# A change to a kernel

A Trainium2 kernel in Tile. Each change is traced through the code before it is run; then its result is given, and at the end why.

## The inputs

From the reference program:

~~~python
D_MODEL = 1024
BATCH = 1
SEQ = 1024
DEPTH = 1
DEC_BATCH = 8
DEC_SEQ = 1
PAST_LEN = 8192
PAGE_SIZE = 128
LRU_WIDTH = D_MODEL
LRU_BLOCKS = 16
LRU_BLOCK = LRU_WIDTH // LRU_BLOCKS
CONV_W = 4
LRU_C = 8.0
N_HEADS = 16
N_KV = 4
HEAD_DIM = D_MODEL // N_HEADS
GROUP = N_HEADS // N_KV
WINDOW = 128
Q_W = N_HEADS * HEAD_DIM
KV_W = N_KV * HEAD_DIM
N_MEM = 256
N_XHEADS = 4
XHEAD_DIM = D_MODEL // N_XHEADS
XW = N_XHEADS * XHEAD_DIM
N_BRANCH = 3
D_FF = -(-8 * D_MODEL // (3 * 256)) * 256
LN_EPS = 1e-5
ALPHA = (2 * DEPTH) ** 0.25
BETA = (8 * DEPTH) ** -0.25
COL_WIDTHS = (LRU_WIDTH, LRU_WIDTH, Q_W, KV_W, KV_W, XW, N_BRANCH * D_MODEL)
SPLIT_IDX = [int(c) for c in np.cumsum(COL_WIDTHS)[:-1]]
IN_COLS = int(sum(COL_WIDTHS))
kernel_name = "hybrid_rglru_swa_memxattn_decode_step"
_drawn_inputs = setup_inputs
def setup_inputs(seed: int = 0) -> dict:
    key = jax.random.key(seed)
    ks = iter(jax.random.split(key, 40))
    nrm = lambda shape, s=1.0: jax.random.normal(next(ks), shape, jnp.float32) * s
    L = DEPTH
    a_init = jax.random.uniform(next(ks), (L, LRU_WIDTH), jnp.float32, 0.9, 0.999)
    return {
        "x_prompt": nrm((BATCH, SEQ, D_MODEL)),
        "x_sample": nrm((DEC_BATCH, DEC_SEQ, D_MODEL)),
        "state_conv": nrm((L, DEC_BATCH, CONV_W - 1, LRU_WIDTH)),
        "state_h": nrm((L, DEC_BATCH, LRU_WIDTH)),
        "cache_win_k": nrm((L, DEC_BATCH, WINDOW, N_KV, HEAD_DIM)),
        "cache_win_v": nrm((L, DEC_BATCH, WINDOW, N_KV, HEAD_DIM)),
        "cache_mem_k": nrm((L, DEC_BATCH, N_MEM, N_XHEADS, XHEAD_DIM)),
        "cache_mem_v": nrm((L, DEC_BATCH, N_MEM, N_XHEADS, XHEAD_DIM)),
        "mem_prompt": nrm((BATCH, N_MEM, D_MODEL)),
        "w_mem_kv": nrm((L, D_MODEL, 2 * XW), D_MODEL ** -0.5),
        "w_in": nrm((L, D_MODEL, IN_COLS), D_MODEL ** -0.5),
        "b_gates": nrm((L, N_BRANCH, D_MODEL), 0.02),
        "conv_w": nrm((L, CONV_W, LRU_WIDTH), CONV_W ** -0.5),
        "conv_b": nrm((L, LRU_WIDTH), 0.02),
        "lru_wa": nrm((L, LRU_BLOCKS, LRU_BLOCK, LRU_BLOCK), LRU_BLOCK ** -0.5),
        "lru_ba": nrm((L, LRU_WIDTH), 0.02),
        "lru_wx": nrm((L, LRU_BLOCKS, LRU_BLOCK, LRU_BLOCK), LRU_BLOCK ** -0.5),
        "lru_bx": nrm((L, LRU_WIDTH), 0.02),
        "lru_lambda": jnp.log(a_init) - jnp.log1p(-a_init),
        "sinks": nrm((L, N_HEADS), 0.5),
        "w_branch": nrm((L, N_BRANCH, D_MODEL, D_MODEL), D_MODEL ** -0.5),
        "w_out": nrm((L, D_MODEL, D_MODEL), BETA * D_MODEL ** -0.5),
        "ln1_g": 1.0 + nrm((L, D_MODEL), 0.02),
        "ln1_b": nrm((L, D_MODEL), 0.02),
        "w_gate_up": nrm((L, D_MODEL, 2 * D_FF), D_MODEL ** -0.5),
        "w_down": nrm((L, D_FF, D_MODEL), BETA * D_FF ** -0.5),
        "ln2_g": 1.0 + nrm((L, D_MODEL), 0.02),
        "ln2_b": nrm((L, D_MODEL), 0.02),
    }
def setup_inputs(seed=0):
    import zlib
    import numpy as np
    out = dict(_drawn_inputs(seed))
    spreads = {}
    factors = {'b_gates': 37.608,
     'lru_ba': 8.0,
     'lru_bx': 7.369,
     'sinks': 30.685,
     'ln1_g': 2.716,
     'ln1_b': 2.797,
     'ln2_g': 7.88,
     'ln2_b': 8.752}
    for name, (base, spread) in spreads.items():
        noise = np.random.default_rng([zlib.crc32(name.encode()), seed]).standard_normal(out[name].shape)
        drawn = base * np.exp(spread * noise) if base else spread * noise
        out[name] = __import__('jax').numpy.asarray(drawn.astype(out[name].dtype))
    for name, factor in factors.items():
        out[name] = (out[name] * factor).astype(out[name].dtype)
    return out
~~~

## The kernel

This version passes the check below. Parts that the changes do not touch are left out, as marked.

~~~python
import math
from contextlib import ExitStack
import concourse.bass as bass
import concourse.tile as tile
from concourse import mybir
F32 = mybir.dt.float32
F32R = mybir.dt.float32r
AF = mybir.ActivationFunctionType
ALU = mybir.AluOpType
AX = mybir.AxisListType
PSUM = bass.MemoryType.PSUM
DRAM = bass.MemoryType.DRAM
P = 128
D = 1024
KT = D // P
TP = 1024
NB = 8
T = TP + NB
CH = ((0, 384), (384, 384), (768, 264))
NM = 256
NF = 22
FPARTS = ((0, 8), (8, 7), (15, 7))
NORM_AT = (0, 3)
BANKS = {"mm": 3, "s": 2, "t": 2, "o": 1}
DEC_VALUES = ((), (), (), (0,1), (2,), (3,), (4, 5), (6, 7))
YR_AFTER = ((2,), (3,), (4,), (5,), (6,), (), (), (7,))
ALPHA = 2.0 ** 0.25
LN_EPS = 1e-5
NEG = -1.0e30
GELU_C = math.sqrt(2.0 / math.pi)
GELU_A = math.sqrt(0.044715)
V_BG, V_CW, V_CB, V_BA, V_BX, V_LAM = 0, 24, 56, 64, 72, 80
V_G1, V_B1, V_G2, V_B2, V_SNK, V_SNKD, V_EPS, V_N = 88, 96, 104, 112, 120, 136, 137, 138
class Builder:
    def __init__(self, ctx, tc, io):
        self.nc = tc.nc
        self.tc = tc
        self.io = io
        self.ctx = ctx
    def slot(self, kind, c, name, n=None):
        return self.slots.tile([P, n or CH[c][1]], F32R, tag=f"{kind}{c}", name=name)
    def bank(self, tag, name):
        return self.psum.tile([P, 512], F32, tag=tag, name=name, bufs=BANKS[tag])
    def split(self, hi, lo, src):
        ins = self.nc.scalar.copy(hi, src).ins
        self.nc.vector.tensor_sub(lo, src, hi.bitcast(F32))
        return ins
    def split_scaled(self, hi, lo, src, scale):
        nc = self.nc
        nc.scalar.mul(hi, src, scale)
        nc.vector.scalar_tensor_tensor(lo, src, scale, hi.bitcast(F32), op0=ALU.mult, op1=ALU.subtract)
    def raw(self, src, n, name):
        r = self.wpool.tile([P, D], F32, tag="wraw", name=name, bufs=self.wb[0])
        self.last_load = self.nc.sync.dma_start(r[:, :n], src).ins
        return r
    def weights(self, src, n, name):
        raw = self.raw(src, n, f"{name}_r")
        hi = self.wpool.tile([P, D], F32R, tag="whi", name=f"{name}_h", bufs=self.wb[1])
        lo = self.wpool.tile([P, D], F32R, tag="wlo", name=f"{name}_l", bufs=self.wb[2])
        self.last_split = self.split(hi[:, :n], lo[:, :n], raw[:, :n])
        return hi, lo
    def mm3(self, ps, terms):
        nc = self.nc
        last = len(terms) - 1
        for i, ((sh, sl), (mh, ml)) in enumerate(terms):
            nc.tensor.matmul(ps, sh, mh, start=i == 0, stop=False)
            nc.tensor.matmul(ps, sh, ml, start=False, stop=False)
            self.last_mm = nc.tensor.matmul(ps, sl, mh, start=False, stop=i == last).ins
    def mm_tile(self, w, act, c, name, tag="mm", nk=KT):
        n = CH[c][1]
        ps = self.bank(tag, name)
        self.mm3(ps[:, :n], [
            ((w[0][:, k * P:(k + 1) * P], w[1][:, k * P:(k + 1) * P]), act[k][c]) for k in range(nk)
        ])
        return ps[:, :n]
    def load_branch(self, src, name):
        nc = self.nc
        act = [[None] * 3 for _ in range(KT)]
        for c, (t0, n) in enumerate(CH):
            for k in range(KT):
                hi, lo = self.slot("H", c, f"{name}h{k}_{c}"), self.slot("L", c, f"{name}l{k}_{c}")
                nc.sync.dma_start(lo.bitcast(F32), src[:, k, t0:t0 + n])
                self.split(hi, lo, lo.bitcast(F32))
                act[k][c] = (hi, lo)
        return act
    def setup(self):
        nc, ctx, tc, io = self.nc, self.ctx, self.tc, self.io
        self.cst = ctx.enter_context(tc.tile_pool(name="cst", bufs=1))
        self.slots = ctx.enter_context(tc.tile_pool(name="slots", bufs=16))
        self.wpool = ctx.enter_context(tc.tile_pool(name="wpool", bufs=3))
        self.wb = (2, 3, 2)
        self.psum = ctx.enter_context(tc.tile_pool(name="psum", bufs=1, space=PSUM))
        self.dram = ctx.enter_context(tc.tile_pool(name="scr", bufs=1, space=DRAM))
        self.ident = self.cst.tile([P, P], F32, name="ident")
        self.mask = self.cst.tile([P, 256], F32, name="mask")
        self.ones = self.cst.tile([P, P], F32R, name="ones")
        self.vec = self.cst.tile([P, V_N], F32, name="vec")
        nc.vector.memset(self.ones.bitcast(F32), 1.0 / D)
    def load_consts(self):
        nc, io = self.nc, self.io
        nc.sync.dma_start(self.vec, io["vec"])
        nc.sync.dma_start(self.ident, io["cst"][:, 0:P])
        nc.sync.dma_start(self.mask, io["cst"][:, P:P + 256])
    def load_x(self, c):
        t0, n = CH[c]
        for k in range(0, KT, 2):
            raw = self.ph.tile([P, TP], F32, tag="cq", name=f"xr{k}_{c}", bufs=6)[:, :2 * n]
            raw = raw.rearrange("p (k t) -> p k t", k=2)
            self.x_loaded = self.nc.sync.dma_start(raw, self.io["xT"][:, k:k + 2, t0:t0 + n]).ins
            for j in range(2):
                hi, lo = self.slot("H", c, f"xh{k + j}_{c}"), self.slot("L", c, f"xl{k + j}_{c}")
                self.split(hi, lo, raw[:, j, :])
                self.x[k + j][c] = (hi, lo)
    def load_mem(self):
        nc, io = self.nc, self.io
        self.memx = []
        for k in range(KT):
            hi, lo = self.slot("H", 0, f"memh{k}", NM), self.slot("L", 0, f"meml{k}", NM)
            if k % 4 == 0:
                raw = self.raw(io["memT"][:, k * NM:(k + 4) * NM], 4 * NM, f"mem{k}")
            self.split(hi, lo, raw[:, (k % 4) * NM:(k % 4 + 1) * NM])
            self.memx.append((hi, lo))
    def mem_kv(self, h):
        nc, io = self.nc, self.io
        mk, mv = [], []
        for m in (2 * h, 2 * h + 1):
            w = self.weights(io["wmk"][m], D, f"wmk{m}")
            ps = self.bank("mm", f"mk{m}")[:, :NM]
            self.mm3(ps, [
                ((w[0][:, k * P:(k + 1) * P], w[1][:, k * P:(k + 1) * P]), self.memx[k]) for k in range(KT)
            ])
            raw = self.sm.tile([P, 256], F32, tag="kvraw", name=f"mkr{m}", bufs=1)
            nc.scalar.copy(raw, ps)
            nc.sync.dma_start(io["o_pmk"][:, m, :], raw)
            hi, lo = self.slot("H", 1, f"mkh{m}", NM), self.slot("L", 1, f"mkl{m}", NM)
            self.split(hi, lo, raw)
            mk.append((hi, lo))
        w = [self.weights(io["wmv"][2 * h + j], D, f"wmv{h}_{j}") for j in range(2)]
        for tt in range(2):
            ps = self.bank("mm", f"mv{h}_{tt}")[:, :256]
            self.mm3(ps, [
                ((self.memx[k][0][:, tt * P:(tt + 1) * P], self.memx[k][1][:, tt * P:(tt + 1) * P]),
                 (w[k // 4][0][:, (k % 4) * 256:(k % 4 + 1) * 256],
                  w[k // 4][1][:, (k % 4) * 256:(k % 4 + 1) * 256])) for k in range(KT)
            ])
            raw = self.sm.tile([P, 256], F32, tag="kvraw", name=f"mvr{h}_{tt}", bufs=1)
            nc.scalar.copy(raw, ps)
            nc.sync.dma_start(io["o_pmv"][:, tt, h * 256:(h + 1) * 256], raw)
            hi, lo = self.slot("H", 2, f"mvh{h}_{tt}", 256), self.slot("L", 2, f"mvl{h}_{tt}", 256)
            self.split(hi, lo, raw)
            mv.append((hi, lo))
        return mk, mv
    def dec_query(self, ps, qd, m, scale):
        self.nc.scalar.mul(qd[:, m * NB:(m + 1) * NB], ps[:, 256:264], scale)
    def mem_query(self, w, q, m, c):
        t0, n = CH[c]
        ps = self.mm_tile(w, self.x, c, f"xq{m}_{c}")
        n = min(n, TP - t0)
        self.split_scaled(q[0][:, t0:t0 + n], q[1][:, t0:t0 + n], ps[:, :n], 1.0 / 16.0)
        if c == 2:
            self.dec_query(ps, self.qdc, m, 1.0 / 16.0)
    def mem_query_tiles(self, m):
        return tuple(self.ph.tile([P, TP], F32R, tag="cq", name=f"cq{e}{m}", bufs=6) for e in "hl")
    def mem_head(self, h, q, mk, mv):
        nc = self.nc
        for half in range(2):
            pt = [self.bank("t", f"cpt{h}_{half}_{kk}") for kk in range(2)]
            for pr in range(2):
                s = self.bank("s", f"cs{h}_{half}_{pr}")
                for u in range(2):
                    qt = half * 4 + pr * 2 + u
                    self.mm3(s[:, u * 256:(u + 1) * 256], [
                        ((q[j][0][:, qt * P:(qt + 1) * P], q[j][1][:, qt * P:(qt + 1) * P]), mk[j]) for j in range(2)
                    ])
                st = self.sm.tile([P, 8], F32, tag="cst", name=f"cst{h}_{half}_{pr}", bufs=4)
                p = self.ph.tile([P, 512], F32, tag="p", name=f"cp{h}_{half}_{pr}", bufs=3)
                nc.vector.tensor_reduce(st[:, 0:2], s.rearrange("p (a b) -> p a b", b=256), axis=AX.X,
                                        op=ALU.max, negate=True)
                for u in range(2):
                    nc.scalar.activation(p[:, u * 256:(u + 1) * 256], s[:, u * 256:(u + 1) * 256], AF.Exp,
# ... lines 181 to 185 left out
                for u in range(2):
                    for kk in range(2):
                        nc.tensor.transpose(pt[kk][:, (pr * 2 + u) * P:(pr * 2 + u + 1) * P],
                                            p[:, u * 256 + kk * P:u * 256 + (kk + 1) * P], self.ident)
            pp = []
            for kk in range(2):
                hi = self.ph.tile([P, 512], F32R, tag="pt", name=f"cph{h}_{half}_{kk}", bufs=4)
                lo = self.ph.tile([P, 512], F32R, tag="pt", name=f"cpl{h}_{half}_{kk}", bufs=4)
                self.split(hi, lo, pt[kk])
                pp.append((hi, lo))
            for j in range(2):
                o = self.bank("o", f"co{h}_{half}_{j}")
                self.mm3(o, [((mv[kk][0][:, j * P:(j + 1) * P], mv[kk][1][:, j * P:(j + 1) * P]), pp[kk])
                             for kk in range(2)])
                ob = self.ph.tile([P, 512], F32, tag="ob", name=f"cob{h}_{half}_{j}", bufs=2)
                nc.scalar.copy(ob, o)
                nc.sync.dma_start(self.scr["c"][:, 2 * h + j, half * 512:(half + 1) * 512], ob)
    def mem_attention(self):
        nc, io = self.nc, self.io
        self.qdc = self.cst.tile([P, KT * NB], F32, name="qdc")
# ... lines 206 to 232 left out
    def win_kv(self):
        nc, io = self.nc, self.io
        self.kd = self.cst.tile([P, 2 * NB], F32, name="kd")
        self.vd = self.cst.tile([NB, 256], F32, name="vd")
        self.vs = []
        w = [self.weights(io["wv"][j], D, f"wv{j}") for j in range(2)]
        for blk in range(9):
            c, off = min(blk // 3, 2), (blk - 3 * min(blk // 3, 2)) * P
            nt = P if blk < 8 else NB
            ps = self.bank("mm", f"v{blk}")[:nt, :256]
            self.mm3(ps, [
                ((self.x[k][c][0][:, off:off + nt], self.x[k][c][1][:, off:off + nt]),
# ... lines 245 to 250 left out
            if blk == 7:
                vraw = self.sm.tile([P, 256], F32, tag="kvraw", name="pwv", bufs=1)
# ... lines 253 to 255 left out
            for half in range(2):
                kind = "H" if blk % 2 == 0 else "L"
                v = self.slots.tile([P, 256], F32R, tag=f"{kind}{half}", name=f"vs{blk}_{half}")
# ... lines 259 to 265 left out
    def win_keys(self, m):
        nc, io = self.nc, self.io
        w = self.weights(io["win"][24 + m], D, f"wk{m}")
        kk = [[self.ph.tile([P, TP], F32R, tag="ks", name=f"ks{m}_{g}_{e}", bufs=5) for e in range(2)]
              for g in range(2)]
        for c, (t0, n) in enumerate(CH):
# ... lines 272 to 280 left out
            if c == 2:
                nc.scalar.copy(self.kd[:, m * NB:(m + 1) * NB], ps[:, 256:264])
                kraw = self.sm.tile([P, P], F32, tag="kvraw", name=f"pwk{m}", bufs=1)
# ... lines 284 to 292 left out
        for c, (t0, n) in enumerate(CH):
# ... lines 294 to 304 left out
    def win_block(self, kv, q, b):
        nc, io = self.nc, self.io
        c, off = min(b // 3, 2), (b - 3 * min(b // 3, 2)) * P
# ... lines 308 to 313 left out
        st = self.sm.tile([P, 24], F32, tag="bst", name=f"bst{kv}_{b}", bufs=4)
        p = self.ph.tile([P, 1024], F32, tag="p", name=f"bp{kv}_{b}", bufs=3)
# ... lines 316 to 342 left out
        for kk in range(nk):
# ... lines 344 to 346 left out
            hi = self.ph.tile([P, 512], F32R, tag="pt", name=f"bph{kv}_{b}_{kk}", bufs=4)
            lo = self.ph.tile([P, 512], F32R, tag="pt", name=f"bpl{kv}_{b}_{kk}", bufs=4)
# ... lines 349 to 352 left out
        for i in range(2):
            ob = self.slots.tile([64, 256], F32, tag="L2", name=f"bob{kv}_{b}_{i}")
# ... lines 355 to 359 left out
    def win_attention(self):
        self.qds = self.cst.tile([P, KT * NB], F32, name="qds")
# ... lines 362 to 376 left out
    def lru_consts(self):
        nc = self.nc
        lam = self.vec[:, V_LAM:V_LAM + KT]
        w = self.cst.tile([P, 8 * KT], F32, name="lruc")
# ... lines 381 to 383 left out
        self.hbg = self.cst.tile([P, 24], F32, name="hbg")
# ... lines 385 to 401 left out
        self.sp4n = self.cst.tile([P, KT], F32, name="sp4n")
        nc.vector.tensor_scalar_mul(self.sp4n, t, -4.0)
    def lru_gelu(self, m):
        nc = self.nc
        w = self.weights(self.io["win"][8 + m], D, f"wyr{m}")
        if m < KT - 1:
            self.ge[m] = [self.slots.tile([P, n], F32, tag=f"H{c}", name=f"ge{m}_{c}") for c, (_, n) in enumerate(CH)]
        else:
            g = self.ph.tile([P, T], F32, tag="xc", name=f"ge{m}", bufs=2)
# ... lines 411 to 418 left out
    def lru_conv(self, m):
        nc, io, ph, vec = self.nc, self.io, self.ph, self.vec
        col = lambda base: vec[:, base + m:base + m + 1]
        big = lambda tag, nm, bufs, dt=F32: ph.tile([P, T], dt, tag=tag, name=f"{nm}{m}", bufs=bufs)
        wx = self.weights(io["win"][m], D, f"wxr{m}")
        wgh = ph.tile([P, 256], F32R, tag="wgh", name=f"wgh{m}", bufs=2)
        wgl = ph.tile([P, 256], F32R, tag="wgl", name=f"wgl{m}", bufs=2)
        self.split(wgh, wgl, self.raw(io["wlru"][m], 256, f"wg{m}")[:, :256])
        xr = ph.tile([P, 3 + T], F32, tag="xr", name=f"xr{m}", bufs=2)
        nc.gpsimd.memset(xr[:, 0:3], 0.0)
        for c, (t0, n) in enumerate(CH):
# ... lines 430 to 446 left out
    def lru_chain(self, m, xc, wgh, wgl, xch, xcl):
        nc, io, ph, vec = self.nc, self.io, self.ph, self.vec
        big = lambda tag, nm, bufs, dt=F32: ph.tile([P, T], dt, tag=tag, name=f"{nm}{m}", bufs=bufs)
# ... lines 450 to 458 left out
        th, sq = big("xt", "th", 2), big("xt", "sq", 2)
# ... lines 460 to 464 left out
        nc.vector.scalar_tensor_tensor(sq, a, 1.0, sq, op0=ALU.add, op1=ALU.mult)
        nc.gpsimd.tensor_scalar(a, th, -1.0, 1.0, op0=ALU.mult, op1=ALU.add)
        nc.vector.scalar_tensor_tensor(ti, ti, 0.5, sq, op0=ALU.mult, op1=ALU.mult)
# ... lines 468 to 473 left out
    def lru_out(self, m, hs):
        row = []
        for c, (t0, n) in enumerate(CH):
            g = hs[:, t0:t0 + n]
            self.nc.vector.scalar_tensor_tensor(g, g, 0.5, self.ge[m][c], op0=ALU.mult, op1=ALU.mult)
            hi, lo = self.slot("H", c, f"ah{m}_{c}"), self.slot("L", c, f"al{m}_{c}")
            self.split(hi, lo, g)
            row.append((hi, lo))
        return row
    def lru(self):
        nc, io = self.nc, self.io
        self.scv = self.cst.tile([P, KT, 3, NB], F32, name="scv")
        self.scvo = self.cst.tile([P, KT, 3, NB], F32, name="scvo")
        self.sh = self.cst.tile([P, KT, NB], F32, name="sh")
        self.sho = self.cst.tile([P, KT, NB], F32, name="sho")
        self.pconv = self.cst.tile([P, KT, 3], F32, name="pconv")
        self.pho = self.cst.tile([P, KT], F32, name="pho")
# ... lines 491 to 507 left out
    def dec_rows(self, qd, m0, dr, name):
        nc = self.nc
        rows = self.sm.tile([NB, 256], F32, tag="drow", name=f"drow_{name}{m0}", bufs=1)
        ps = self.bank("t", f"drt_{name}{m0}")
        for i in range(2):
            nc.tensor.transpose(ps[:NB, i * P:(i + 1) * P], qd[:, (m0 + i) * NB:(m0 + i + 1) * NB], self.ident)
        nc.scalar.copy(rows, ps[:NB, :256])
        nc.sync.dma_start(dr, rows)
    def dec_mem(self, h):
        nc, io, ph = self.nc, self.io, self.dp
        qr = self.dram.tile([NB, 256], F32, name=f"dcq{h}")
        self.dec_rows(self.qdc, 2 * h, qr, "c")
        sc = ph.tile([P, 2, NB], F32, tag="dsc", name=f"dcs{h}", bufs=1)
        for b in range(NB):
            if b % 2 == 0:
                qb = ph.tile([P, 512], F32, tag="dq", name=f"dcq{b}_{h}", bufs=2)
                nc.sync.dma_start(qb.rearrange("p (b d) -> p b d", b=2), qr[b:b + 2, :].partition_broadcast(P))
            kk = ph.tile([P, 512], F32, tag="dk", name=f"dck{b}_{h}", bufs=2)
            nc.sync.dma_start(kk.rearrange("p (t d) -> p t d", t=2),
                              io["cmk"][b, :, h * 256:(h + 1) * 256].rearrange("(t p) d -> p t d", p=P))
            for kt in range(2):
                junk = ph.tile([P, 256], F32, tag="dj", name=f"dcj{b}_{h}_{kt}", bufs=1)
# ... lines 530 to 532 left out
        ps = self.bank("t", f"dct{h}")
        for kt in range(2):
            nc.tensor.transpose(ps[:NB, kt * P:(kt + 1) * P], sc[:, kt, :], self.ident)
        pr = ph.tile([NB, 256], F32, tag="dp", name=f"dcp{h}", bufs=1)
        st = self.sm.tile([P, 8], F32, tag="cst", name=f"dcst{h}", bufs=4)
# ... lines 538 to 541 left out
        pd = self.dram.tile([NB, 256], F32, name=f"dcpd{h}")
        nc.sync.dma_start(pd, pr)
        for b in range(NB):
            if b % 2 == 0:
                pb = ph.tile([P, 512], F32, tag="dq", name=f"dcpb{b}_{h}", bufs=2)
                nc.sync.dma_start(pb.rearrange("p (b k) -> p b k", b=2), pd[b:b + 2, :].partition_broadcast(P))
            vv = ph.tile([P, 512], F32, tag="dk", name=f"dcv{b}_{h}", bufs=2)
            nc.sync.dma_start(vv.rearrange("p (f k) -> p f k", f=2),
                              io["cmvT"][b, h * 256:(h + 1) * 256, :].rearrange("(f p) k -> p f k", p=P))
            for f in range(2):
                junk = ph.tile([P, 256], F32, tag="dj", name=f"dcw{b}_{h}_{f}", bufs=1)
# ... lines 553 to 555 left out
    def dec_win(self):
        nc, io, ph = self.nc, self.io, self.ph
        krow = self.cst.tile([NB, 256], F32, name="krow")
        ps = self.bank("t", "dkt")
# ... lines 560 to 562 left out
        vcol = self.cst.tile([P, 4, NB], F32, name="vcol")
        ps = self.bank("t", "dvt")
# ... lines 565 to 569 left out
        qr = self.dram.tile([NB, D], F32, name="dsq")
# ... lines 571 to 573 left out
        self.dec_sc = ph.tile([P, P], F32, tag="dsc", name="dss", bufs=1)
        self.dec_out = ph.tile([P, KT, NB], F32, tag="dout", name="dso", bufs=1)
    def dec_win_scores(self, b):
        nc, io, ph = self.nc, self.io, self.ph
        kk = ph.tile([P, 512], F32, tag="dk", name=f"dsk{b}", bufs=2)
        nc.sync.dma_start(kk[:, :256], io["cwk"][b])
        nc.sync.dma_start(kk[0:1, :256], self.win_rows[0][b:b + 1, :])
        for hp in range(2):
            qb = ph.tile([P, 512], F32, tag="dq", name=f"dsq{b}_{hp}", bufs=3)
            nc.sync.dma_start(qb, self.dec_q[b:b + 1, hp * 512:(hp + 1) * 512].partition_broadcast(P))
            for j in range(2):
                kv = 2 * hp + j
                junk = ph.tile([P, 256], F32, tag="dj", name=f"dsj{b}_{kv}", bufs=1)
                j3 = junk.rearrange("p (g d) -> p g d", g=4)
                nc.vector.tensor_mul(j3, qb[:, j * 256:(j + 1) * 256].rearrange("p (g d) -> p g d", g=4),
                                     kk[:, kv * 64:(kv + 1) * 64].unsqueeze(1).to_broadcast([P, 4, 64]))
                nc.vector.tensor_reduce(self.dec_sc[:, b * 16 + kv * 4:b * 16 + kv * 4 + 4], j3, axis=AX.X, op=ALU.add)
    def dec_win_turn(self):
        nc, io, ph = self.nc, self.io, self.ph
        for name, cache, row in (("o_swk", "cwk", self.win_rows[0]), ("o_swv", "cwv", self.win_rows[1])):
            nc.sync.dma_start(io[name][:, 0:P - 1, :], io[cache][:, 1:P, :])
            nc.sync.dma_start(io[name][:, P - 1, :], row)
        ps = self.bank("o", "dst")
        nc.tensor.transpose(ps[:, :P], self.dec_sc, self.ident)
        return ps
    def dec_win_softmax(self, ps):
        nc, io, ph = self.nc, self.io, self.ph
        pr = ph.tile([P, P], F32, tag="dp", name="dsp", bufs=1)
        st = self.sm.tile([P, 8], F32, tag="cst", name="dsst", bufs=4)
# ... lines 603 to 611 left out
        self.dec_p = self.dram.tile([NB, 16, P], F32, name="dspd")
        return pr
    def dec_win_values(self, b):
        nc, io, ph = self.nc, self.io, self.ph
        vv = ph.tile([P, 512], F32, tag="dk", name=f"dsv{b}", bufs=2)
        v3 = vv.rearrange("p (v k) -> p v k", v=4)
        for e in range(2):
            nc.sync.dma_start(v3[e * 64:(e + 1) * 64], io["cwvT"][b].rearrange("v d k -> d v k"))
        nc.gpsimd.tensor_copy(v3[:, :, 0], self.win_rows[2][:, :, b])
        for hp in range(2):
            pb = ph.tile([P, 512], F32, tag="dq", name=f"dspb{b}_{hp}", bufs=3)
# ... lines 623 to 626 left out
            for i in range(4):
                m = 4 * hp + i
                junk = ph.tile([P, 256], F32, tag="dj", name=f"dsw{b}_{m}", bufs=1)
# ... lines 630 to 633 left out
    def merge(self, act_a):
        nc, io = self.nc, self.io
        M = [self.acc.tile([P, T], F32, tag="acc", name=f"M{m}", bufs=8) for m in range(KT)]
# ... lines 637 to 639 left out
        def gate(step, br, m):
            n_ = ids[br]
            w = self.weights(io["win"][36 + 8 * n_ + m], D, f"wg{br}{m}")
            ts_ = []
            for c, (t0, n) in enumerate(CH):
                ps = self.mm_tile(w, self.x, c, f"g{br}{m}_{c}", tag=("s", "t", "s")[c])
                t = self.ph.tile([P, CH[c][1]], F32, tag=f"gt{c}", name=f"t{br}{m}_{c}", bufs=2)
                nc.scalar.activation(t, ps, AF.Tanh, bias=self.hbg[:, 8 * n_ + m:8 * n_ + m + 1], scale=0.5)
                ts_.append(t)
            gates[step, m] = ts_
        def product(step, br, m):
            wb = self.weights(io["wbr"][8 * ids[br] + m], D, f"wb{br}{m}")
            for c, (t0, n) in enumerate(CH):
                ps = self.mm_tile(wb, act, c, f"br{br}{m}_{c}")
                t = gates[step, m][c]
                dst = M[m][:, t0:t0 + n]
                if step == 0:
                    nc.vector.scalar_tensor_tensor(dst, t, 1.0, ps, op0=ALU.add, op1=ALU.mult)
                    continue
                nc.vector.scalar_tensor_tensor(t, t, 1.0, ps, op0=ALU.add, op1=ALU.mult)
                nc.vector.tensor_add(dst, dst, t)
                if step == 2:
                    hi, lo = self.slot("H", c, f"mh{m}_{c}"), self.slot("L", c, f"ml{m}_{c}")
                    self.split(hi, lo, dst)
                    merged[m][c] = (hi, lo)
        for step, br in enumerate("acs"):
            gate(step, br, 0)
            gate(step, br, 1)
            if br != "a":
                act = self.load_branch(self.scr[br], f"b{br}")
            for m in range(KT):
                product(step, br, m)
                if m + 2 < KT:
                    gate(step, br, m + 2)
                if step == 0 and m == 0:
                    self.dec_win()
                with self.tc.issue_after(self.last_load), self.tc.issue_after(self.last_mm), \
                        self.tc.issue_after(self.last_split):
                    if step == 0:
                        self.dec_win_scores(m)
                    elif step == 1 and m == 0:
                        ps = self.dec_win_turn()
                    elif step == 1 and m == 1:
                        pr = self.dec_win_softmax(ps)
                    elif step == 1 and m == 2:
                        nc.sync.dma_start(self.dec_p.rearrange("b h k -> (b h) k"), pr)
                    elif step == 1:
                        for b in DEC_VALUES[m]:
                            self.dec_win_values(b)
        return merged
    def resident(self, src, nk, name):
        nc = self.nc
        raw = self.raw(src, nk * P, f"{name}_r")
        out = []
        for c in range(3):
            k0, k1 = 3 * c, min(3 * c + 3, nk)
            n = (k1 - k0) * P
            hi, lo = self.slot("H", c, f"{name}h{c}", n), self.slot("L", c, f"{name}l{c}", n)
            self.split(hi, lo, raw[:, k0 * P:k1 * P])
            out += [(hi[:, i * P:(i + 1) * P], lo[:, i * P:(i + 1) * P]) for i in range(k1 - k0)]
        return out
    def mm_res(self, w, act, c, name, tag="mm"):
        n = CH[c][1]
        ps = self.bank(tag, name)
        self.mm3(ps[:, :n], [(w[k], act[k][c]) for k in range(len(w))])
        return ps[:, :n]
    def col_mean(self, s, n, name):
        nc = self.nc
        hi = self.ph.tile([P, 384], F32R, tag="lh", name=f"{name}h", bufs=1)[:, :n]
        lo = self.ph.tile([P, 384], F32R, tag="ll", name=f"{name}l", bufs=1)[:, :n]
        self.split(hi, lo, s)
        ps = self.bank("o", f"{name}p")[:, :n]
        nc.tensor.matmul(ps, self.ones, hi, start=True, stop=False)
        nc.tensor.matmul(ps, self.ones, lo, start=False, stop=True)
        return ps
    def layer_norm(self, c, r, s1, gcol, emit, name):
        nc, ph = self.nc, self.ph
        n = CH[c][1]
        yield
        mu = self.col_mean(s1, n, f"{name}mu{c}")
        s2 = ph.tile([P, 384], F32, tag="s2", name=f"{name}s2{c}", bufs=1)[:, :n]
        for m in range(KT):
            nc.vector.tensor_sub(r[m], r[m], mu)
            sq = s2 if m == 0 else ph.tile([P, 384], F32, tag="sq", name=f"{name}sq{c}_{m}", bufs=2)[:, :n]
            nc.scalar.activation(sq, r[m], AF.Square)
            if m:
                nc.vector.tensor_add(s2, s2, sq)
        yield
        var = self.col_mean(s2, n, f"{name}va{c}")
        rs = ph.tile([P, 384], F32, tag="rs", name=f"{name}rs{c}", bufs=1)[:, :n]
        nc.scalar.activation(rs, var, AF.Sqrt, bias=self.vec[:, V_EPS:V_EPS + 1])
        nc.vector.reciprocal(rs, rs)
        for m in range(KT):
            nc.vector.scalar_tensor_tensor(r[m], r[m], self.vec[:, gcol + m:gcol + m + 1], rs, op0=ALU.mult,
                                           op1=ALU.mult)
            emit(m, r[m])
    def norm_step(self):
        if self.norm is not None:
            with self.tc.issue_after(self.last_mm):
                next(self.norm, None)
    def norm_start(self, norm):
        self.norm = norm
        next(norm)
    def last_layer_norm(self, c, r, product, gcol, emit):
        nc, ph = self.nc, self.ph
        n = CH[c][1]
        ones = self.ones.bitcast(F32)
        tile_ = lambda tag, name, bufs: ph.tile([P, 384], F32, tag=tag, name=name, bufs=bufs)[:, :n]
        s1, s2 = tile_("s1", "ls1", 1), tile_("s2", "ls2", 1)
        c0 = tile_("xres", "c0", 3)
        e1, e2 = self.bank("t", "le1")[:, :n], self.bank("t", "le2")[:, :n]
        def square(m):
            sq = s2 if m == 0 else tile_("sq", f"lsq{m}", 2)
            nc.scalar.activation(sq, r[m], AF.Square)
            return sq
        def account(m):
            sq = square(m)
            if m == 1:
                SUM.tensor_add(s1, r[0], r[1])
            elif m:
                SUM.tensor_add(s1, s1, r[m])
            if m:
                SUM.tensor_add(s2, s2, sq)
        def shift(m):
            nc.vector.tensor_sub(r[m], r[m], c0)
        SUM = nc.gpsimd
        for m in range(KT):
            ps = product(m)
            if m in NORM_AT:
                self.norm_step()
            nc.vector.scalar_tensor_tensor(r[m], ps, 0.5, r[m], op0=ALU.mult, op1=ALU.add)
            if m == 1:
                nc.vector.tensor_add(s1, r[0], r[1])
            elif m in (2, 3):
                nc.vector.tensor_add(s1, s1, r[m])
            elif m == 4:
                with self.tc.issue_after(self.last_mm):
                    mean = self.col_mean(s1, n, "c0m")
                nc.scalar.mul(c0, mean, 2.0)
                for k in range(KT):
                    shift(k)
                for k in range(5):
                    account(k)
            elif m in (5, 6):
                account(m)
        sq = square(7)
        nc.tensor.matmul(e1, ones, s1, start=True, stop=False)
        nc.tensor.matmul(e2, ones, s2, start=True, stop=False)
        nc.tensor.matmul(e1, ones, r[7], start=False, stop=True)
        nc.tensor.matmul(e2, ones, sq, start=False, stop=True)
        mu, rs = tile_("xres", "lmu", 3), tile_("rs", "lrs", 1)
        nc.scalar.activation(rs, e1, AF.Square)
        nc.scalar.copy(mu, e1)
        nc.vector.tensor_sub(rs, e2, rs)
        nc.scalar.activation(rs, rs, AF.Sqrt, bias=self.vec[:, V_EPS:V_EPS + 1])
        nc.vector.reciprocal(rs, rs)
        for m in range(KT):
            nc.vector.tensor_sub(r[m], r[m], mu)
            nc.vector.tensor_mul(r[m], r[m], rs)
            emit(m, r[m], self.vec[:, gcol + m:gcol + m + 1])
    def out_proj(self, merged):
        nc, io, ph = self.nc, self.io, self.ph
        self.accs = [self.acc.tile([P, T], F32, tag="acc", name=f"acc{m}", bufs=8) for m in range(KT)]
# ... lines 803 to 805 left out
        for c, (t0, n) in enumerate(CH):
            s1 = ph.tile([P, 384], F32, tag="s1", name=f"o1s{c}", bufs=1)[:, :n]
            rs = []
            for m in range(KT):
                if c == 0:
                    w[m] = self.resident(io["wout"][m], KT, f"wo{m}")
                ps = self.mm_res(w[m], merged, c, f"op{m}_{c}", tag=("mm", "s")[m % 2])
                if m in NORM_AT:
                    self.norm_step()
                xr = ph.tile([P, 384], F32, tag="xres", name=f"xres{m}_{c}", bufs=3)[:, :n]
                nc.sync.dma_start(xr, io["xT"][:, m, t0:t0 + n])
                nc.scalar.mul(xr, xr, ALPHA)
                r = self.accs[m][:, t0:t0 + n]
                nc.vector.scalar_tensor_tensor(r, ps, 0.5, xr, op0=ALU.mult, op1=ALU.add)
                if m == 1:
                    nc.vector.tensor_add(s1, rs[0], r)
                elif m > 1:
                    nc.vector.tensor_add(s1, s1, r)
                rs.append(r)
            def emit(m, v, c=c):
                bias = self.vec[:, V_B1 + m:V_B1 + m + 1]
                hi, lo = self.slot("H", c, f"hh{m}_{c}"), self.slot("L", c, f"hl{m}_{c}")
                nc.scalar.activation(hi, v, AF.Identity, bias=bias)
                nc.vector.scalar_tensor_tensor(lo, v, bias, hi.bitcast(F32), op0=ALU.add, op1=ALU.subtract)
                nc.gpsimd.tensor_scalar(v, v, bias, ALPHA, op0=ALU.add, op1=ALU.mult)
                h[m][c] = (hi, lo)
            self.norm_start(self.layer_norm(c, rs, s1, V_G1, emit, "n1"))
        return h
    def ffn(self, h):
        nc, io, ph = self.nc, self.io, self.ph
        def gate_up(f, c, wg, wu, j):
            t0, n = CH[c]
            pg = self.mm_tile(wg, h, c, f"fg{f}_{c}", tag=("s", "t")[c % 2])
            self.norm_step()
            t = ph.tile([P, 384], F32, tag="gt", name=f"ft{f}_{c}", bufs=3)[:, :n]
            nc.scalar.activation(t, pg, AF.Tanh, scale=0.5)
            nc.vector.scalar_tensor_tensor(t, t, 1.0, pg, op0=ALU.add, op1=ALU.mult)
            pu = self.mm_tile(wu, h, c, f"fu{f}_{c}")
            nc.vector.tensor_mul(t, t, pu)
            hi, lo = self.slot("H", c, f"gh{f}_{c}"), self.slot("L", c, f"gl{f}_{c}")
            self.split(hi, lo, t)
            g[j][c] = (hi, lo)
        for p, (f0, nf) in enumerate(FPARTS):
            g = [[None] * 3 for _ in range(nf)]
            todo = []
            for j in range(nf):
                f = f0 + j
                wg = self.weights(io["wgu"][f], D, f"wfg{f}")
# ... lines 854 to 856 left out
            if p < 2:
                for m in range(KT):
                    w = self.weights(io["wdn"][m][:, f0 * P:(f0 + nf) * P], nf * P, f"wd{p}_{m}")
                    for c, (t0, n) in enumerate(CH):
                        ps = self.mm_tile(w, g, c, f"d{p}_{m}_{c}", nk=nf)
                        a = self.accs[m][:, t0:t0 + n]
                        nc.vector.scalar_tensor_tensor(a, ps, 0.5, a, op0=ALU.mult, op1=ALU.add)
        w, self.norm = [None] * KT, None
        for c, (t0, n) in enumerate(CH):
            rs = [self.accs[m][:, t0:t0 + n] for m in range(KT)]
            def product(m, c=c):
                return self.mm_res(w[m], g, c, f"dl{m}_{c}", tag=("mm", "s")[m % 2])
            def emit(m, v, scale=1.0, t0=t0, n=n):
                nc.scalar.activation(v, v, AF.Identity, bias=self.vec[:, V_B2 + m:V_B2 + m + 1], scale=scale)
                nc.sync.dma_start(io["o_y"][:, m, t0:t0 + n], v)
            if c == 2:
                self.last_layer_norm(c, rs, product, V_G2, emit)
                break
            s1 = ph.tile([P, 384], F32, tag="s1", name=f"o2s{c}", bufs=1)[:, :n]
            for m, r in enumerate(rs):
                if c == 0:
                    w[m] = self.resident(io["wdn"][m][:, f0 * P:(f0 + nf) * P], nf, f"wdl{m}")
                ps = product(m)
                if m in NORM_AT:
                    self.norm_step()
                nc.vector.scalar_tensor_tensor(r, ps, 0.5, r, op0=ALU.mult, op1=ALU.add)
                if m == 1:
                    nc.vector.tensor_add(s1, rs[0], r)
                elif m > 1:
                    nc.vector.tensor_add(s1, s1, r)
            self.norm_start(self.layer_norm(c, rs, s1, V_G2, emit, "n2"))
    def build(self):
        nc, tc, io = self.nc, self.tc, self.io
        self.setup()
        self.sm = self.ctx.enter_context(tc.tile_pool(name="sm", bufs=4))
        self.scr = {b: self.dram.tile([P, KT, T], F32, name=f"scr_{b}") for b in "cs"}
        self.cdec = self.cst.tile([P, KT, NB], F32, name="cdec")
        with tc.tile_pool(name="dp", bufs=1) as self.dp:
            with tc.tile_pool(name="ph1", bufs=1) as self.ph:
                self.mem_attention()
            with tc.tile_pool(name="ph2", bufs=1) as self.ph:
                self.win_attention()
        with tc.tile_pool(name="ph3", bufs=1) as self.ph:
            act_a = self.lru()
        with tc.tile_pool(name="acc", bufs=8) as self.acc:
            with tc.tile_pool(name="ph4", bufs=1) as self.ph:
                merged = self.merge(act_a)
            with tc.tile_pool(name="ph5", bufs=1) as self.ph:
                h = self.out_proj(merged)
                self.ffn(h)
_INS = {
    "xT": (P, KT, T), "memT": (P, KT * NM), "wmk": (KT, P, D), "wmv": (8, P, D), "win": (60, P, D), "wv": (2, P, D),
    "wbr": (24, P, D), "wout": (KT, P, D), "wgu": (2 * NF, P, D), "wdn": (KT, P, NF * P), "wlru": (KT, P, 256),
    "vec": (P, V_N), "cst": (P, P + 256), "scv": (P, KT, 3, NB), "sh": (P, KT, NB), "cwk": (NB, P, 256),
    "cwv": (NB, P, 256), "cwvT": (NB, 4, 64, P), "cmk": (NB, NM, D), "cmvT": (NB, D, NM),
}
_OUTS = {
# ... lines 914 to 917 left out
def _pack(i):
    import numpy as np
    f = {k: np.asarray(v) for k, v in i.items()}
    def mtiles(w):
        k, m = w.shape
        return w.reshape(k // P, P, m // P, P).transpose(2, 1, 0, 3).reshape(m // P, P, k)
    def halves(w):
        return w.reshape(2, 4, P, 256).transpose(0, 2, 1, 3).reshape(2, P, D)
    def cols(v):
        return v.reshape(-1, P).T
    o = {}
    x = np.concatenate([f["x_prompt"].reshape(TP, D), f["x_sample"].reshape(NB, D)], axis=0)
# ... lines 930 to 941 left out
    blk = np.zeros((KT, P, 256), np.float32)
    for j, name in enumerate(("lru_wa", "lru_wx")):
        w = f[name][0].reshape(KT, 2, 64, 64)
        for e in range(2):
# ... lines 946 to 948 left out
    o["vec"] = np.concatenate(
        [cols(f["b_gates"][0]), cols(f["conv_w"][0]), cols(f["conv_b"][0]), cols(f["lru_ba"][0]), cols(f["lru_bx"][0]),
         cols(f["lru_lambda"][0]), cols(f["ln1_g"][0]), cols(f["ln1_b"][0]), cols(f["ln2_g"][0]), cols(f["ln2_b"][0]),
         np.broadcast_to(snk, (P, 16)), np.tile(snk, NB).reshape(P, 1), np.full((P, 1), LN_EPS, np.float32)], axis=1)
    q, m = np.arange(P)[:, None], np.arange(256)[None, :]
    band = np.where((m <= q + P) & (m > q), 0.0, NEG).astype(np.float32)
    o["cst"] = np.concatenate([np.eye(P, dtype=np.float32), band], axis=1)
    o["scv"] = f["state_conv"][0].reshape(NB, 3, KT, P).transpose(3, 2, 1, 0)
    o["sh"] = f["state_h"][0].reshape(NB, KT, P).transpose(2, 1, 0)
# ... lines 958 to 961 left out
    o["cmvT"] = f["cache_mem_v"][0].reshape(NB, NM, D).transpose(0, 2, 1)
    return {k: np.ascontiguousarray(v) for k, v in o.items()}
def _unpack(r):
    import numpy as np
# ... lines 966 to 975 left out
    )
    return tuple(np.ascontiguousarray(a) for a in outs)
def _program():
    import concourse.bacc as bacc
    nc = bacc.Bacc("TRN2", target_bir_lowering=False, num_devices=1, dynamic_dma_scratch_size=1024)
    io = {n: nc.dram_tensor(n, s, F32, kind="ExternalInput").ap() for n, s in _INS.items()}
    io.update({n: nc.dram_tensor(n, s, F32, kind="ExternalOutput").ap() for n, s in _OUTS.items()})
    with tile.TileContext(nc) as tc, ExitStack() as ctx:
        Builder(ctx, tc, io).build()
    return nc
def kernel(**inputs):
    from concourse.bass_utils import run_bass_kernel_spmd
    arrays = _pack(inputs)
    nc = _program()
    r = run_bass_kernel_spmd(nc, [arrays], core_ids=[0])
    return _unpack(r.results[0])
~~~

## The check

Each version is built for the chip and then run in the instruction-level simulator with its race detector on. The run must end, and the outputs must be finite and agree with the reference within bounds. A version can fail by a data race, a semaphore race, a deadlock, NaN or inf, wrong values, a read of memory that it has not written, or a refusal by the build. The simulator fills memory that was never written with NaN and refuses most reads of bytes that still belong to an earlier tile. Tile gives a tile its slot at its first write; tiles of one tag take their slots in the order in which the code first writes them, while other ready work may be reordered; a deadlock over slots is found when the kernel is built.

## Change 1, to the kernel above

~~~diff
--- before.py
+++ after.py
@@ -21,6 +21,8 @@
 NF = 22
 FPARTS = ((0, 8), (8, 7), (15, 7))
 NORM_AT = (0, 3)
+LATE = 4
+LAST_CH = ((0, 0, 384), (1, 0, 384), (2, 0, 136), (2, 136, 128))
 BANKS = {"mm": 3, "s": 2, "t": 2, "o": 1}
 DEC_VALUES = ((), (), (), (0,1), (2,), (3,), (4, 5), (6, 7))
 YR_AFTER = ((2,), (3,), (4,), (5,), (6,), (), (), (7,))
@@ -59,13 +61,13 @@
         lo = self.wpool.tile([P, D], F32R, tag="wlo", name=f"{name}_l", bufs=self.wb[2])
         self.last_split = self.split(hi[:, :n], lo[:, :n], raw[:, :n])
         return hi, lo
-    def mm3(self, ps, terms):
+    def mm3(self, ps, terms, closes=True):
         nc = self.nc
         last = len(terms) - 1
         for i, ((sh, sl), (mh, ml)) in enumerate(terms):
             nc.tensor.matmul(ps, sh, mh, start=i == 0, stop=False)
             nc.tensor.matmul(ps, sh, ml, start=False, stop=False)
-            self.last_mm = nc.tensor.matmul(ps, sl, mh, start=False, stop=i == last).ins
+            self.last_mm = nc.tensor.matmul(ps, sl, mh, start=False, stop=closes and i == last).ins
     def mm_tile(self, w, act, c, name, tag="mm", nk=KT):
         n = CH[c][1]
         ps = self.bank(tag, name)
@@ -96,6 +98,8 @@
         self.ones = self.cst.tile([P, P], F32R, name="ones")
         self.vec = self.cst.tile([P, V_N], F32, name="vec")
         nc.vector.memset(self.ones.bitcast(F32), 1.0 / D)
+        self.shift = self.cst.tile([P, P], F32R, name="shift")
+        nc.vector.memset(self.shift.bitcast(F32), -2.0 / 256)
     def load_consts(self):
         nc, io = self.nc, self.io
         nc.sync.dma_start(self.vec, io["vec"])
@@ -714,7 +718,7 @@
         return ps
     def layer_norm(self, c, r, s1, gcol, emit, name):
         nc, ph = self.nc, self.ph
-        n = CH[c][1]
+        n = r[0].shape[1]
         yield
         mu = self.col_mean(s1, n, f"{name}mu{c}")
         s2 = ph.tile([P, 384], F32, tag="s2", name=f"{name}s2{c}", bufs=1)[:, :n]
@@ -740,49 +744,46 @@
     def norm_start(self, norm):
         self.norm = norm
         next(norm)
-    def last_layer_norm(self, c, r, product, gcol, emit):
+    def last_layer_norm(self, n, r, product, gcol, emit):
         nc, ph = self.nc, self.ph
-        n = CH[c][1]
         ones = self.ones.bitcast(F32)
-        tile_ = lambda tag, name, bufs: ph.tile([P, 384], F32, tag=tag, name=name, bufs=bufs)[:, :n]
+        tile_ = lambda tag, name, bufs, dt=F32: ph.tile([P, 384], dt, tag=tag, name=name, bufs=bufs)[:, :n]
         s1, s2 = tile_("s1", "ls1", 1), tile_("s2", "ls2", 1)
-        c0 = tile_("xres", "c0", 3)
+        hi, lo = (ph.tile([P, n], F32R, tag=f"c0{e}", name=f"c0{e}", bufs=1) for e in "hl")
         e1, e2 = self.bank("t", "le1")[:, :n], self.bank("t", "le2")[:, :n]
-        def square(m):
+        def account(m):
             sq = s2 if m == 0 else tile_("sq", f"lsq{m}", 2)
             nc.scalar.activation(sq, r[m], AF.Square)
-            return sq
-        def account(m):
-            sq = square(m)
+            if m == 7:
+                return sq
             if m == 1:
-                SUM.tensor_add(s1, r[0], r[1])
+                nc.gpsimd.tensor_add(s1, r[0], r[1])
             elif m:
-                SUM.tensor_add(s1, s1, r[m])
+                nc.gpsimd.tensor_add(s1, s1, r[m])
             if m:
-                SUM.tensor_add(s2, s2, sq)
-        def shift(m):
-            nc.vector.tensor_sub(r[m], r[m], c0)
-        SUM = nc.gpsimd
+                nc.gpsimd.tensor_add(s2, s2, sq)
         for m in range(KT):
-            ps = product(m)
+            ps = product(m, last=m < LATE)
             if m in NORM_AT:
                 self.norm_step()
+            if m >= LATE:
+                nc.tensor.matmul(ps, self.shift, hi, start=False, stop=False)
+                nc.tensor.matmul(ps, self.shift, lo, start=False, stop=True)
             nc.vector.scalar_tensor_tensor(r[m], ps, 0.5, r[m], op0=ALU.mult, op1=ALU.add)
             if m == 1:
-                nc.vector.tensor_add(s1, r[0], r[1])
-            elif m in (2, 3):
-                nc.vector.tensor_add(s1, s1, r[m])
-            elif m == 4:
+                s = tile_("rs", "lc0", 1)
+                nc.vector.tensor_add(s, r[0], r[1])
+                self.split(hi, lo, s)
+            elif m == LATE - 1:
                 with self.tc.issue_after(self.last_mm):
-                    mean = self.col_mean(s1, n, "c0m")
-                nc.scalar.mul(c0, mean, 2.0)
-                for k in range(KT):
-                    shift(k)
-                for k in range(5):
+                    c0 = self.bank("o", "c0")[:, :n]
+                    nc.tensor.matmul(c0, self.shift, hi, start=True, stop=False)
+                    nc.tensor.matmul(c0, self.shift, lo, start=False, stop=True)
+                for k in range(LATE):
+                    nc.vector.scalar_tensor_tensor(r[k], c0, 0.5, r[k], op0=ALU.mult, op1=ALU.add)
                     account(k)
-            elif m in (5, 6):
-                account(m)
-        sq = square(7)
+            elif m >= LATE:
+                sq = account(m)
         nc.tensor.matmul(e1, ones, s1, start=True, stop=False)
         nc.tensor.matmul(e2, ones, s2, start=True, stop=False)
         nc.tensor.matmul(e1, ones, r[7], start=False, stop=True)
@@ -862,19 +863,23 @@
                         a = self.accs[m][:, t0:t0 + n]
                         nc.vector.scalar_tensor_tensor(a, ps, 0.5, a, op0=ALU.mult, op1=ALU.add)
         w, self.norm = [None] * KT, None
-        for c, (t0, n) in enumerate(CH):
+        for i, (c, off, n) in enumerate(LAST_CH):
+            t0 = CH[c][0] + off
             rs = [self.accs[m][:, t0:t0 + n] for m in range(KT)]
-            def product(m, c=c):
-                return self.mm_res(w[m], g, c, f"dl{m}_{c}", tag=("mm", "s")[m % 2])
+            gi = [(hi[:, off:off + n], lo[:, off:off + n]) for hi, lo in (g[k][c] for k in range(nf))]
+            def product(m, last=True, i=i, n=n, gi=gi):
+                ps = self.bank(("mm", "s")[m % 2], f"dl{m}_{i}")[:, :n]
+                self.mm3(ps, [(w[m][k], gi[k]) for k in range(nf)], last)
+                return ps
             def emit(m, v, scale=1.0, t0=t0, n=n):
                 nc.scalar.activation(v, v, AF.Identity, bias=self.vec[:, V_B2 + m:V_B2 + m + 1], scale=scale)
                 nc.sync.dma_start(io["o_y"][:, m, t0:t0 + n], v)
-            if c == 2:
-                self.last_layer_norm(c, rs, product, V_G2, emit)
+            if i == len(LAST_CH) - 1:
+                self.last_layer_norm(n, rs, product, V_G2, emit)
                 break
-            s1 = ph.tile([P, 384], F32, tag="s1", name=f"o2s{c}", bufs=1)[:, :n]
+            s1 = ph.tile([P, 384], F32, tag="s1", name=f"o2s{i}", bufs=1)[:, :n]
             for m, r in enumerate(rs):
-                if c == 0:
+                if i == 0:
                     w[m] = self.resident(io["wdn"][m][:, f0 * P:(f0 + nf) * P], nf, f"wdl{m}")
                 ps = product(m)
                 if m in NORM_AT:
@@ -884,7 +889,7 @@
                     nc.vector.tensor_add(s1, rs[0], r)
                 elif m > 1:
                     nc.vector.tensor_add(s1, s1, r)
-            self.norm_start(self.layer_norm(c, rs, s1, V_G2, emit, "n2"))
+            self.norm_start(self.layer_norm(i, rs, s1, V_G2, emit, "n2"))
     def build(self):
         nc, tc, io = self.nc, self.tc, self.io
         self.setup()
~~~

### Trace

1. The diff in order.
 - Constants: `LATE = 4`, and `LAST_CH` with four chunks.
 - `mm3`: a `closes` flag that gates the last `stop`.
 - `setup`: `self.shift`, [128,128] F32R in `cst`, filled with -2/256.
 - `layer_norm`: `n` comes from `r[0].shape[1]`.
 - `last_layer_norm`: takes `n`. New tags `c0h` and `c0l` (bufs 1), a transient `lc0` on tag `rs`, and `c0` in PSUM tag `o`. The shift is folded into the PSUM group for m >= 4, and the old SBUF `c0` on `xres` is gone.
 - `ffn` tail: loops over `LAST_CH`, slices `g` and `accs`, and builds its own `product`. `i` replaces `c` in names.

2. Chunk arithmetic. `LAST_CH` gives columns 0..384, 384..768, 768+0..136 = 768..904, and 768+136..+128 = 904..1032. The union is exactly T = 1032, with no overlap. The slices of `g[k][2]` (264 wide) are 0:136 and 136:264, in bounds. The second starts at byte 544, a multiple of 4. All of `g[0..6][0..2]` must be filled by `gate_up` first. The lines in `ffn` that call `gate_up` are left out, but the old tail read the same tiles, and the diff does not alter that producer.

3. Closures. `product` binds `i`, `n` and `gi` as defaults; `nf` stays 7 and `w` is the one list. `w[m][k]` for k = 0..6 comes from `resident(..., 7, ...)`, which yields 3+3+1 = 7 pairs. Weights are built only at `i == 0`, so each `w[m]` exists before chunks 1 to 3. The call `product(m, last=m < LATE)` matches the keyword. The comprehension's `hi, lo` stay local to it.

4. `layer_norm` width. In `out_proj`, `r = self.accs[m][:, t0:t0 + n]` has width `n`, so `shape[1]` gives 384, 384, 264 as before. In the tail it gives 384, 384, 136. `s1` is sliced to the same `n`. The first argument is now only a name suffix, because `CH[c]` is no longer read there.

5. Does the generator schedule still end? At i = 0 `self.norm` is None, so steps do nothing. `norm_start` after chunk 0 runs to the first yield. Chunk 1 steps at m = 0 (mean, squares) and m = 3 (variance, emit). Chunk 2 finishes norm 1, and the last chunk finishes norm 2 at m = 3. None is left unfinished.

6. Group flags. For m = 0..3, `closes=True` gives `stop` on the 21st matmul. For m = 4..7 the 21 matmuls leave the group open, then `matmul(ps, self.shift, hi, start=False, stop=False)` and the `lo` one with `stop=True` follow. All write the same `ps[:, :128]`. Could another `start=True` clear that bank's bits between? `norm_step` runs only for m in (0, 3), and other products own other banks. The Trainium skill's PSUM page limits the clearing to the output's bank and quadrants, so the partial sum survives. The vector read of `ps` is traced after the closing matmul.

7. Operand types. `self.shift`, `hi` and `lo` are all F32R. `self.shift` is written through `bitcast(F32)` with -1/128, a power of two. `split` writes `hi` on ScalarE and `lo` on VectorE in F32R, the form used by `col_mean`. `c0` is read by one VectorE instruction whose other input `r[k]` is in SBUF, so only one input is from PSUM. GpSimd touches only `r`, `s1`, `sq` and `s2`, all SBUF.

8. Value of the shift. s = r0 + r1 at m = 1; all 128 partitions summed cover 256 features. Times -2/256 this is -2·mean. With factor 0.5 in both `scalar_tensor_tensor` forms, every r becomes r - mean. m = 0..3 are shifted once through `c0`, and m = 4..7 once through `ps`. No tile is shifted twice, since the old loop over KT is gone. The two paths differ only by fp32 rounding.

9. Sums by hand. After m = 3: k = 0 shifts r0 and squares into s2. k = 1 shifts r1, s1 = r0 + r1 (both shifted), s2 += sq. k = 2, 3 add on. m = 4, 5, 6 add on. m = 7: `account` writes an `sq` tile and returns it, so s1 holds 0..6, and `r[7]` and `sq` enter by the e1 and e2 matmuls. The old unshifted s1 writes are removed, so nothing stale is included. Mean and E[x²] are over 1024 with `ones` = 1/1024. Subtracting a common offset leaves the normalised result unchanged; taking it from two tiles rather than four still leaves a small residual mean.

10. Slots, tag `rs` (bufs 1). First writes: norm 1's rs in chunk 2, then `lc0` at m = 1, norm 2's rs at m = 3, then `lrs`. `lc0` is read only by `split` at m = 1, before norm 2's rs is written, and norm 1's rs is finished at chunk 2's m = 3. No cycle. Had `lc0` been read by the `c0` matmuls after m = 3 there would be one; only `hi` and `lo` are.

11. Other tags. `s2`: norm 2 first writes it at m = 0 and last reads it in the m = 3 `col_mean`; `ls2` is first written afterwards in `account(0)`. `s1`: `o2s2` is read at m = 0 and `ls1` is written after m = 3. `sq`: two slots, each released by its adder; the m = 7 one needs only an earlier one freed. Bank `o`: mean at m = 0, variance at m = 3, then `c0`, whose writer waits for the variance's Sqrt read. That Sqrt waits only on `lc0` and its own matmuls. `t` banks are first written by e1 and e2 at the end.

12. `issue_after(self.last_mm)` around `c0`: `last_mm` is product 3's last matmul, already traced. The dependencies of `hi` go back to product 1, so no cycle through TensorE forms.

13. Aliasing in `accs`. Norm 2's emit writes and sends columns 768..904; the last chunk updates 904..1032. Disjoint columns. The in-place shifts of r0 and r1 follow the reads for `s`, an ordering Tile records.

14. Space in ph5, bytes per partition. slots (1536+1536+1056)·2·16 = 132096. wpool 7·4096 = 28672. cst as printed 8192. sm 1024+1024+128+384 = 2560. acc 8·4128 = 33024. ph5 printed: s1, s2, rs, lh, ll 7680, xres 4608, sq 3072, gt 4608 = 19968. The sum is 224512. Added: 512 + 512 + 512 = 1536, giving 226048. The SBUF page gives 229376 active; less the requested 1024 scratch that leaves at most 228352, so at most 2304 are spare on the printed lines. Earlier phases gain only the 512 of `shift`; their totals cannot be formed, as lines in `lru_conv`, `lru_chain` and `win_attention` are left out.

15. Weighing. No fault follows from the printed lines. The riskiest new access is the accumulation of the shift into an open product group, closed by `start=False` into the same bank and `stop=True` on the `lo` matmul. Next is `lc0` on the single `rs` slot, closed by its only readers being in `self.split(hi, lo, s)` at m = 1. The remaining doubt is space in phases that cannot be summed. The forecast is that the version will pass.

Verdict before the run: it passes the check (chance of passing: 86 in 100).

### Result

The version passed the check.

## Why change 1 passed

A near version deadlocked:

~~~text
DeadlockException: Deadlock detected!
Tile n2va2h_20505 (needed by I-20507, InstTensorCopy from kernel.py::47) is waiting for a slot of tag 'lh' of pool 'ph5' (bufs=1); all of that tag's slots are held by lc0h_20368.
If the tiles on a line above must be live at the same time, raise bufs= for their tag or give some of them another tag.
  line 994, in kernel: nc = _program()
  line 988, in _program: with tile.TileContext(nc) as tc, ExitStack() as ctx:
~~~

From that version to this one:

~~~diff
--- before.py
+++ after.py
@@ -750,5 +750,5 @@
         tile_ = lambda tag, name, bufs, dt=F32: ph.tile([P, 384], dt, tag=tag, name=name, bufs=bufs)[:, :n]
         s1, s2 = tile_("s1", "ls1", 1), tile_("s2", "ls2", 1)
-        hi, lo = tile_("lh", "lc0h", 1, F32R), tile_("ll", "lc0l", 1, F32R)
+        hi, lo = (ph.tile([P, n], F32R, tag=f"c0{e}", name=f"c0{e}", bufs=1) for e in "hl")
         e1, e2 = self.bank("t", "le1")[:, :n], self.bank("t", "le2")[:, :n]
         def account(m):
~~~

The easiest break was the lifetime of the `hi`, `lo` pair. It is written by `self.split(hi, lo, s)` at m = 1. It is read by the `c0` matmuls after m = 3 and by the shift matmuls of m = 4 to 7. Between these, `self.norm_step()` at m = 3 resumes norm 2, whose `col_mean` writes new tiles on tags `lh` and `ll`, one slot each.

The near version took `hi` and `lo` from those tags. Its message names this: `n2va2h_20505` waits for a slot of tag `lh`, held by `lc0h_20368`. The likely rest of the cycle is that the pair's last readers come later in the code. The `c0` tile also needs the single `o` bank, which the variance uses first, and the variance matmuls need the `lh` tile.

The passing line, `ph.tile([P, n], F32R, tag=f"c0{e}", ...)`, gives the pair tags of its own, so `col_mean` finds `lh` and `ll` free once its mean matmuls are done. The transient `lc0` can share `rs` because `split` at m = 1 is its last reader. The deciding rule, that a bufs=1 tag's slot stays held until its tile's last access (here a read), fits the message and the code. The build found it, so no program reached a chip.

The trace in hindsight. Step 10 came nearest: it found that a tile read by the `c0` matmuls after m = 3 would deadlock on `rs`, and that "only `hi` and `lo` are". The tags of that pair appear only in step 1, and step 11 lists `s2`, `s1`, `sq`, `o` and `t` but never tests `lh` and `ll` against `c0h` and `c0l`, where the near version failed. Step 14 recounts: 224512 + 1536 = 226048, leaving at most 2304 of 228352. The pass settles the space doubt for the phases it could not sum, and the left-out lines of step 2. Whether PSUM accumulation behaves so on a chip was not run.

To carry over. When a new tile in a bufs=1 tag is to live across a resumed generator such as `norm_step`, list each tag that the generator writes there and check that none is the tile's own. A tile that is dead before the resume may share.
